# A change to a kernel

A Trainium2 kernel in raw Bass. Each change is traced through the code before it is run; then its result is given, and at the end why.

## The inputs

From the reference program:

~~~python
D_MODEL = 2048
BATCH = 1
SEQ = 512
DEPTH = 1
CHUNK = 64
D_MIX = D_MODEL
ATTN_WIDTH = D_MIX // 2
SSD_WIDTH = D_MIX - ATTN_WIDTH
ATTN_HEAD_DIM = 128
ATTN_Q_HEADS = ATTN_WIDTH // ATTN_HEAD_DIM
ATTN_KV_HEADS = 2
ROPE_THETA = 500000.0
ROPE_PARTIAL_DIV = 4
IDX_HEADS = 16
IDX_HEAD_DIM = 64
IDX_TOPK_MAX = 256
Q_BLOCK = 128
SSD_HEAD_DIM = 64
SSD_HEADS = SSD_WIDTH // SSD_HEAD_DIM
SSD_GROUPS = 4
SSD_HEADS_PER_GROUP = SSD_HEADS // SSD_GROUPS
SSD_STATE = 128
SSD_CONV = 4
SSD_CHUNK = CHUNK
SSD_XBC_WIDTH = SSD_WIDTH + 2 * SSD_GROUPS * SSD_STATE
DEEPNORM_ALPHA = (2.0 * DEPTH) ** 0.25
DEEPNORM_BETA = (8.0 * DEPTH) ** -0.25
LN_EPS = 1e-5
RMS_EPS = 1e-5
IN_WIDTHS = (
    ATTN_Q_HEADS * ATTN_HEAD_DIM,
    ATTN_KV_HEADS * ATTN_HEAD_DIM,
    ATTN_KV_HEADS * ATTN_HEAD_DIM,
    ATTN_WIDTH,
    IDX_HEADS * IDX_HEAD_DIM,
    IDX_HEAD_DIM,
    IDX_HEADS,
    SSD_WIDTH,
    SSD_XBC_WIDTH,
    SSD_HEADS,
)
IN_TOTAL = sum(IN_WIDTHS)
VALUE_COL = 2
def setup_inputs(seed=0):
    out = dict(first_inputs(seed))
    for name, value in second_inputs(seed + 1).items():
        if name != "x":
            out[name + "_2"] = value
    return out
def setup_inputs(seed=0):
    import zlib
    import numpy as np
    out = dict(_drawn_inputs(seed))
    spreads = {}
    factors = {'conv_b': 7.585,
     'ln_b': 3.834,
     'norm1_g_2': 5.291,
     'gm_norm_g_2': 8.0,
     'gm_bs_2': 4.269,
     'q_norm_g_2': 8.0,
     'k_norm_g_2': 8.0,
     'out_norm_g_2': 6.091,
     'norm2_g_2': 4.954,
     'b_group_2': 8.0,
     'b_route_2': 8.0}
    for name, (base, spread) in spreads.items():
        noise = np.random.default_rng([zlib.crc32(name.encode()), seed]).standard_normal(out[name].shape)
        drawn = base * np.exp(spread * noise) if base else spread * noise
        out[name] = __import__('jax').numpy.asarray(drawn.astype(out[name].dtype))
    for name, factor in factors.items():
        out[name] = (out[name] * factor).astype(out[name].dtype)
    return out
~~~

## The kernel

This version passes the check below. Parts that the changes do not touch are left out, as marked.

~~~python
import concourse.bass as bass
from concourse import mybir
from contextlib import ExitStack
import numpy as np
F32 = mybir.dt.float32
I32 = mybir.dt.int32
ALU = mybir.AluOpType
ACT = mybir.ActivationFunctionType
AX = mybir.AxisListType
P = 128
S = 512
D = 2048
TT = S // P
KD = D // P
BLK = 64
# ... lines 16 to 22 stand in the diff
QH, KVH, DH = 8, 2, 128
# ... lines 24 to 31 left out
def host_constants():
# ... lines 33 to 43 left out
    parts = {
# ... lines 45 to 53 left out
        "thresholds": np.broadcast_to((np.arange(8) * BLK).astype(np.float32)[None, :], (P, 8)),
# ... lines 55 to 60 stand in the diff
        "own32": (np.arange(32)[None, :] == p % 32),
    }
    at, cols, out = 0, {}, []
    for name, a in parts.items():
        a = np.ascontiguousarray(a).astype(np.float32)
        cols[name] = (at, at + a.shape[1])
# ... lines 67 to 69 left out
CONST, COLS = host_constants()
# ... lines 71 to 73 left out
    def do(self, ins, sem=None, value=None):
        if sem is None:
            self.n += 1
            ins.then_inc(self.own, 1)
            self.last = (self.own, self.n)
        else:
            if value is None:
                value = self.counts[sem.name] = self.counts.get(sem.name, 0) + 1
            ins.then_inc(sem, 1)
            self.last = (sem, value)
    def settle(self):
        self.eng.wait_ge(*self.last)
def program(nc, a, out):
    ctx = ExitStack()
    with ctx:
        def sb(name, shape, dt=F32):
            return ctx.enter_context(nc.sbuf_tensor(name, shape, dt))
        sems = {}
        def sem(name):
            if name not in sems:
                sems[name] = ctx.enter_context(nc.semaphore(name))
            return sems[name]
        RX = sb("RX", [P, 8192])
        RH = sb("RH", [P, 8192])
        RM = sb("RM", [P, 8192])
        RW = sb("RW", [P, 8192])
        RA = sb("RA", [P, 10240])
        RG = sb("RG", [P, 6144])
        cst = sb("cst", [P, CONST.shape[1]])
        C = {k: cst[:, i:j] for k, (i, j) in COLS.items()}
        ident = C["ident"]
        ps = [ctx.enter_context(nc.psum_tensor(f"bank{i}", [P, 512], F32)) for i in range(8)]
        X = RX[:, :].rearrange("p (k t) -> p k t", k=KD)
        H = RH[:, :].rearrange("p (t d) -> p t d", t=TT)
# ... lines 108 to 161 left out
        gate2 = RA[:, 7680:8704]
# ... lines 163 to 172 left out
        xgT = [RG[:, 4096 + 1024 * u:4096 + 1024 * (u + 1)].rearrange("p (j h s) -> p j h s", j=8, h=2) for u in range(2)]
        yb = [RA[:, 1024 * u:1024 * u + 1024] for u in range(2)]
        xmul = RA[:, 4096:5120].rearrange("p (j h s) -> p j h s", j=8, h=2)
# ... lines 176 to 189 stand in the diff
        dtb = sb("dtb", [P, 16])
        alog = sb("alog", [P, 16])
        dsk = sb("dsk", [P, 16])
        packrow = sb("packrow", [108, P])
# ... lines 194 to 215 left out
        MV = sb("MV", [P, 6, KD])
# ... lines 217 to 235 left out
        pg = sb("pg", [P, TT])
# ... lines 237 to 239 left out
        o2 = RA[:, 6480:6512].rearrange("p (t e) -> p t e", t=TT)
# ... lines 241 to 248 stand in the diff
        E12 = RA[:, 6512:6768].rearrange("p (k t e) -> p k t e", k=2, t=TT)
        prod = RA[:, 7200:7456].rearrange("p (k t e) -> p k t e", k=2, t=TT)
        cnt = RA[:, 7456:7680].rearrange("p (e n) -> p e n", n=7)
        passed = RA[:, 6144:6200].rearrange("p (m n) -> p m n", n=7)
        over_of = RA[0:1, 8704:8704 + NOVER * NE].rearrange("p (b e) -> p b e", e=NE)
        spent = [x[:, :, :].rearrange("p t h -> p (t h)") for x in (dt_, dtA, nacum, tot)]
        nbk, bend = spent[2][:, 0:NE], spent[2][:, NE:2 * NE]
        rank_, full64, slot, blk = (spent[3][:, 8 * n:8 * n + 8] for n in range(4))
        twin, dyn, upto_e, held = (RA[:, b:b + NE] for b in (7344, 7376, 7408, 7200))
        later = spent[3][:, 32:64]
        per_e = RA[:, 7232:7328].rearrange("p (v e) -> p v e", v=3)
# ... lines 260 to 283 stand in the diff
        chunks += [("z", w_in, C_Z + 512 * i, 512, 16, True) for i in range(2)]
# ... lines 285 to 303 left out
        def plan(key, b):
            use[key] = (b, times[b])
            times[b] += 1
# ... lines 307 to 418 left out
        for n, stage in enumerate(STAGES):
# ... lines 420 to 435 left out
            if n == 1:
                plan("LT", 7)
                for tt in range(TT):
                    for q in range(2):
                        plan(("hS", tt, q), 4 + (2 * tt + q) % 3)
# ... lines 441 to 447 stand in the diff
            b, n = use[key]
            eng.wait_ge(bank_full[b], n + 1)
            return ps[b]
        def freed(key):
            b, n = use[key]
            return bank_free[b], n + 1
# ... lines 454 to 461 left out
# ... lines 462 to 475 stand in the diff
        OVER_PIECES = ((10, 11, 12, 13, 0, 1), (2, 3, 4, 5, 6, 7))
        in_static = [len(range(s, 6 * NE, PIECES)) for s in range(PIECES)]
        block = ctx.enter_context(nc.Block())
        def bcast_row(row):
            return row.partition_broadcast(P)
        @block.sync
        def _(sp):
# ... lines 483 to 513 left out
            expert_at = [None]
            def expert_piece(n):
                pos, which = divmod(n, 6)
# ... lines 517 to 519 left out
            for c, q in loads:
                kind, w, col, width, kk, _ = chunks[c]
# ... lines 522 to 542 left out
                if n == 1:
                    sp.wait_ge(x_landed, 16 * TT)
                    rest = slice(ident_cols.stop, None)
                    sp.dma_start(cst[:, rest], a["const"][:, rest]).then_inc(sem("const_landed"), 16)
                if n == 4:
                    for dst, src in SMALL[1:]:
                        sp.dma_start(dst, src).then_inc(small_landed, 16)
            last_in = [max(m for m in range(len(loads)) if m % 4 == s) for s in range(4)]
            sp.wait_ge(slot_free, max(last_in[0:2]) + 1)
            expert_piece(6)
            expert_piece(7)
            sp.wait_ge(slot_free, max(last_in[2:4]) + 1)
            expert_piece(8)
            expert_piece(9)
            sp.wait_ge(slot_free, len(loads))
            expert_piece(10)
            expert_piece(11)
            sp.wait_ge(sem("xn_stored"), 16 * TT)
            expert_piece(12)
            expert_piece(13)
            for n in range(PIECES, 6 * NE):
                pos, which = divmod(n - PIECES, 6)
                done = last_block[pos] + 1
                if which in (GATE0, UP0):
                    sp.wait_ge(sem("half_up"), done)
                if which in (GATE1, UP1):
                    sp.wait_ge(sem("up_done"), done)
                if which == DOWN0:
                    sp.wait_ge(sem("half_down"), done)
                if which == DOWN1:
                    sp.wait_ge(sem("down_done"), done)
# ... lines 574 to 581 stand in the diff
            with sp.Fori(0, NOVER // 2) as i:
                with sp.If(i * 2 < over):
                    for u in range(2):
                        e = sp.value_load(blki[0:1, bass.ds(i * 2 + u, 1)], min_val=0, max_val=NE - 1)
                        at = OVER_PIECES[u]
                        sp.wait_ge(sem("half_up"), i * 2 + (NST - 1 + u))
                        sp.dma_start(pieces[at[GATE0]], wgv[0][e]).then_inc(sem(f"piece{at[GATE0]}"), 16)
                        sp.dma_start(pieces[at[UP0]], wuv[0][e]).then_inc(sem(f"piece{at[UP0]}"), 16)
                        sp.wait_ge(sem("up_done"), i * 2 + (NST - 1 + u))
                        sp.dma_start(pieces[at[GATE1]], wgv[1][e]).then_inc(sem(f"piece{at[GATE1]}"), 16)
                        sp.dma_start(pieces[at[UP1]], wuv[1][e]).then_inc(sem(f"piece{at[UP1]}"), 16)
# ... lines 593 to 602 stand in the diff
# ... lines 603 to 608 left out
            for s in range(6 * KD):
# ... lines 610 to 628 left out
                pool.dma_start(mring[:, s % 2, :], wm[:, kt, v * D:(v + 1) * D]).then_inc(mod_landed[s % 2], 16)
# ... lines 630 to 633 left out
            for h in range(2):
                part = slice(1024 * h, 1024 * h + 1024)
# ... lines 636 to 675 stand in the diff
            def claim(key):
                b, n = use[key]
                if n:
                    pe.wait_ge(bank_free[b], n)
                return ps[b]
            def full(ins, key):
                ins.then_inc(bank_full[use[key][0]], 1)
                last[0] = (bank_full[use[key][0]], use[key][1] + 1)
# ... lines 684 to 897 left out
            def route_first():
                bk = claim("LT")
                pe.wait_ge(sem("router_folded"), 1)
                for k in range(8):
                    pe.wait_ge(*freed(("hR", k)))
                    lo = 64 * (k % 2)
                    ins = nc.tensor.matmul(bk[lo:lo + 36, :], WR[:, k, :], XP[:, k, :], start=k < 2, stop=False, skip_group_check=True)
                ins.then_inc(sem("first_routed"), 1)
            def route_rows(tt):
# ... lines 907 to 909 left out
                for j in range(8):
                    lo = 64 * (j % 2)
# ... lines 912 to 943 left out
            def index_scores(part):
                pe.wait_ge(sem("index_turned"), 1)
                for m in part:
                    hd, i = IX[m]
                    bk = claim(("IX", i, hd))
                    lo, nk = 64 * (hd % 2), (i + 1) * P
# ... lines 950 to 996 left out
            bk = claim("rank")
            pe.wait_ge(sem("choice_ready"), 1)
            nc.tensor.matmul(bk[:, 0:P], C["before"], EM.rearrange("p t e -> p (t e)"), start=True, stop=False, skip_group_check=True)
            for s in range(TT):
# ... lines 1001 to 1012 stand in the diff
                    pe.wait_ge(sem("t_taken"), taken)
                for j in range(8):
                    ins = nc.tensor.transpose(ps[j // 4][:, (j % 4) * P:(j % 4 + 1) * P], xgx[w][:, j, :], ident)
# ... lines 1016 to 1034 left out
            for b in range(NST):
                u, pos = b % 2, BLOCKS[b][0]
                pe.wait_ge(sem("xt_ready"), b + 1)
                if b:
                    pe.wait_ge(sem("gu_copied"), b)
                for h in range(2):
# ... lines 1041 to 1046 stand in the diff
                turn_gu(u)
# ... lines 1048 to 1054 left out
            pe.wait_ge(sem("over_known"), 1)
            over = pe.value_load(nbi[0:1, 0:1], min_val=0, max_val=NOVER - 1)
            with pe.Fori(0, NOVER // 2) as i:
                with pe.If(i * 2 < over):
                    for u in range(2):
                        at = OVER_PIECES[u]
                        pe.wait_ge(sem("xt_ready"), i * 2 + (NST + u + 1))
# ... lines 1062 to 1077 left out
        def _(act):
# ... lines 1079 to 1106 left out
            def work(c):
# ... lines 1108 to 1145 left out
                if kind in ("small", "q", "kv", "qi", "va", "q2", "k2", "ua"):
                    st.settle()
                    act.sem_inc(sem("copied"), 1)
                if kind in ("q2", "k2"):
                    act.wait_ge(sem("mean_ready"), ("q2", "k2").index(kind) + 1)
                    fn(rs[:, 0:16], rs[:, 0:16], ACT.Sqrt, sem("root_ready"))
            def square_part(i, j):
# ... lines 1153 to 1155 left out
                act.sem_inc(sem("part_squared"), 1)
            def take_rows(tt):
                key = ("hS", tt, 0)
                bk = filled(act, key)
                if tt >= 2:
                    act.wait_ge(sem("rows_routed"), tt - 1)
                fn(XS[tt % 2][:, 0:4, :], bk[:, :].rearrange("p (j t) -> p j t", j=4), ACT.Copy, *freed(key))
            def store_row(tt):
                act.dma_start(xn2_d[tt * P:(tt + 1) * P, :], XNs[tt]).then_inc(sem("xn_stored"), 16)
            def root_row(tt):
                act.wait_ge(sem("row_mean"), tt + 1)
                fn(rs[:, 16 + tt:17 + tt], rs[:, 16 + tt:17 + tt], ACT.Sqrt, sem("row_root"))
            def scale_row(tt):
# ... lines 1169 to 1174 left out
            def last_rows():
# ... lines 1176 to 1191 left out
                act.wait_ge(sem("row_scaled"), 1)
# ... lines 1193 to 1198 stand in the diff
                        hd, i = IX[m]
# ... lines 1200 to 1209 left out
            def load_steps(i):
# ... lines 1211 to 1217 stand in the diff
                fn(sqj, Z[:, c, g * 256:(g + 1) * 256], ACT.Square, accum_out=ss[:, i:i + 1])
                st.settle()
                act.sem_inc(sem("ms_summed"), 1)
            def ssd_first():
                act.wait_ge(sem("cum_ready"), 1)
                fn(eac[:, :, :], nacum[:, :, :], ACT.Exp, scale=-1.0)
                fn(cdec[:, :, :], tot[:, :, :], ACT.Exp)
                fn(dec[:, :, :], dec[:, :, :], ACT.Exp, sem("cum_exp"))
                fn(packrow[0:64, :], filled(act, "rows")[0:64, 0:P], ACT.Copy, *freed("rows"), scale=-1.0)
                act.wait_ge(*freed("rows"))
                act.dma_start(rows_d, packrow[0:64, :]).then_inc(sem("rows_stored"), 16)
                key = ("T", first["small"], 0)
                fn(kiT, filled(act, key)[:, :], ACT.Copy, *freed(key))
                act.wait_ge(sem("rows_stored"), 16)
                for i in range(3):
                    load_steps(i)
            def ssd_last():
                for i in range(16):
# ... lines 1236 to 1270 left out
            def weigh(h):
# ... lines 1272 to 1279 left out
                act.sem_inc(sem("a_ready"), 1)
# ... lines 1281 to 1289 left out
                fn(rs[:, 0:16], rs[:, 0:16], ACT.Sqrt, sem("root_ready"))
            def store_gates():
                act.wait_ge(sem("mod_out"), 6)
                for n, v in enumerate((2, 5)):
                    act.dma_start(gates_d[n].rearrange("(p k) -> p k", k=KD), MV[:, v, :]).then_inc(sem("gate_stored"), 16)
            def gated2():
                act.wait_ge(sem("mean_ready"), 4)
                fn(rs[:, 0:16], rs[:, 0:16], ACT.Sqrt, sem("root_ready"))
                for g in range(4):
                    take_head(4 + g)
                for half in range(2):
                    act.dma_start(gate2[64 * half:64 * half + 64, :], gates_d[1, 1024 * half:1024 * half + 1024].partition_broadcast(64)).then_inc(sem("gate2_landed"), 16)
            def stage(n):
                for c in STAGES[n]:
# ... lines 1304 to 1321 left out
                    if c == SB_AT + 1:
                        soften(3)
                        head_root(2)
                        take_head(2)
                        weigh(3)
                        act.wait_ge(sem("gate_stored"), 32)
                        act.dma_start(gate, bcast_row(gates_d[0])).then_inc(sem("gate_landed"), 16)
                        head_root(3)
                        take_head(3)
                        work(c)
# ... lines 1332 to 1420 left out
            fn(e2v[:, :], e2v[:, :], ACT.Exp, sem("pair_exp"))
            def copy_gu(u):
                nc.scalar.activation(GUs[u], ps[2][:, 0:256], ACT.Copy).then_inc(sem("gu_copied"), 1)
            def silu_gate(u):
                nc.scalar.activation(SGt[u], ps[3][:, 0:256].rearrange("p (m x s) -> p m x s", m=2, x=2)[:, :, 0, :], ACT.Silu).then_inc(sem("silu_gate"), 1)
# ... lines 1426 to 1430 left out
            act.wait_ge(sem("over_known"), 1)
            over = act.value_load(nbi[0:1, 0:1], min_val=0, max_val=NOVER - 1)
            with act.Fori(0, NOVER // 2) as i:
                with act.If(i * 2 < over):
                    for u in range(2):
                        act.wait_ge(sem("up_done"), i * 2 + (NST + u + 1))
                        copy_gu(u)
# ... lines 1438 to 1450 stand in the diff
            v = nc.vector
            st = Steps(dve, sem("dve_done"))
            def tt_(dst, x, y, op, s=None, n=None):
                st.do(v.tensor_tensor(dst, x, y, op), s, n)
            def ts(dst, x, s1, s2, op0, op1=None, s=None, n=None):
                if op1 is None:
                    st.do(v.tensor_scalar(dst, x, s1, None, op0), s, n)
                else:
                    st.do(v.tensor_scalar(dst, x, s1, s2, op0, op1), s, n)
            def stt(dst, x, sc, y, op0, op1, s=None, n=None):
                st.do(v.scalar_tensor_tensor(out=dst, in0=x, scalar=sc, in1=y, op0=op0, op1=op1), s, n)
            def per(x, shape):
                return x.unsqueeze(len(x.shape)).to_broadcast(shape)
# ... lines 1464 to 1624 left out
            def work(c):
# ... lines 1626 to 1660 left out
                elif kind == "out":
                    if i == 0:
                        dve.wait_ge(x_landed, 32 * TT)
                    for tt in range(TT):
                        key = ("P", c, tt)
                        part = H[:, tt, i * 512:(i + 1) * 512]
# ... lines 1667 to 1689 left out
            def add_part(c, tt):
                key = ("P", c, tt)
                cols = slice((c - first["out2"]) * 512, (c - first["out2"] + 1) * 512)
                tt_(gtmp, filled(dve, key)[:, :], gate[:, cols], ALU.mult, *freed(key))
                dve.wait_ge(*freed(key))
                part = H[:, tt, cols]
# ... lines 1696 to 1716 left out
            def last_rows(c):
# ... lines 1718 to 1730 left out
                ts(XNs[3], H[:, 3, :], rs[:, 19:20], None, ALU.mult, s=sem("row_scaled"))
                st.do(v.tensor_copy(LTs[64:100, :], filled(dve, "LT")[64:100, :]), sem("logits_dve"))
            def heads(x, n=64):
# ... lines 1734 to 1740 stand in the diff
                dve.sem_inc(sem("clamped"), 1)
            def middle(i):
# ... lines 1743 to 1748 left out
                dve.sem_inc(sem("decay_ready"), 1)
            def back(i):
                c, g = divmod(i, SG)
                cols = slice(g * 256, (g + 1) * 256)
# ... lines 1753 to 1841 left out
            def softplus(h):
# ... lines 1843 to 1845 left out
                for j in range(4):
                    part = tri(SPall, j)[:, 0:P]
# ... lines 1848 to 2010 left out
            tt_(e2v[:, :], e2v[:, :], e1v[:, :], ALU.subtract, sem("pair_in"))
            for E, o in ((E1, o1), (E2, o2)):
                for g in range(NG):
                    tt_(E[:, :, 8 * g:8 * g + 8], o[:, :, :], oh[:, :, g:g + 1].to_broadcast([P, TT, 8]), ALU.mult)
# ... lines 2015 to 2029 stand in the diff
            st.settle()
            st.do(v.tensor_tensor_scan(upto_e, C["ones"][:, 0:NE], twin, 0.0, ALU.mult, ALU.add))
            st.do(v.tensor_reduce(full64[:, :], passed, AX.X, ALU.add))
# ... lines 2033 to 2051 left out
            tt_(per_e[:, 0], per_e[:, 0], twin, ALU.mult)
            stt(dyn, dyn, NST - 1.0, twin, ALU.add, ALU.subtract)
            st.settle()
# ... lines 2055 to 2116 stand in the diff
            def take_turned(w, taken):
                for n in range(2):
                    part = slice(4 * n, 4 * n + 4)
                    ins = v.tensor_tensor(xmul[:, part], ps[n][:, :].rearrange("p (j h s) -> p j h s", j=4, h=2),
                                          per(by_chunk(G2[:, :])[:, part], [P, 4, 2, BLK]), ALU.mult)
                ins.then_inc(sem("t_taken"), 1)
                dve.wait_ge(sem("t_taken"), taken)
                v.tensor_tensor(xgT[w], xmul, per(by_chunk(MV[:, 3, :]), [P, 8, 2, BLK]), ALU.add).then_inc(sem("xt_ready"), 1)
# ... lines 2125 to 2139 stand in the diff
                if b:
                    dve.wait_ge(sem("up_done"), b)
# ... lines 2142 to 2149 stand in the diff
                    for u in range(2):
                        dve.wait_ge(sem("silu_gate"), i * 2 + (NST + u + 1))
                        hidden(u)
                        dve.wait_ge(sem("t_done"), i * 2 + (NST + u + 2))
# ... lines 2154 to 2167 stand in the diff
        "w_gate_2", "w_up_2", "w_down_2"]
# ... lines 2169 to 2183 left out
~~~

## The check

Each version is built for the chip and then run in the instruction-level simulator with its race detector on. The run must end, and the outputs must be finite and agree with the reference within bounds. A version can fail by a data race, a semaphore race, a deadlock, NaN or inf, wrong values, a read of memory that it has not written, or a refusal by the build. The simulator fills memory that was never written with NaN and refuses most reads of bytes that still belong to an earlier tile.

## Change 1, to the kernel above

~~~diff
--- before.py
+++ after.py
@@ -16,7 +16,6 @@
 NE, NG, EPG, DE = 32, 4, 8, 256
 NOVER = 16
 KEPT, TWINS = 3, 2
-TWIN_AT = (10, 18)
 NST = NE + TWINS
 NCOL = NST + NOVER + 2
 PIECES = 14
@@ -55,6 +54,7 @@
         "block_no": np.broadcast_to(np.arange(BLK, dtype=np.float32)[None, :], (P, BLK)),
         "pick_no": (tok[:, None, :] + np.array([1.0, 1.0 + S])[None, :, None]).reshape(P, 2 * TT),
         "half_off": p // BLK - 2.0,
+        "row_no": p,
         "nowhere": 4.0 * S * 8 + 2.0 * p,
         "rank4": np.broadcast_to((4.0 - np.arange(4))[None, :], (P, 4)),
         "rank8": np.broadcast_to((8.0 - np.arange(8))[None, :], (P, 8)),
@@ -176,14 +176,13 @@
         GUs = [RA[:, 5632 + 256 * u:5888 + 256 * u] for u in range(2)]
         SGt = [RA[:, 5120 + 128 * u:5248 + 128 * u].rearrange("p (m s) -> p m s", m=2) for u in range(2)]
         hb = [RA[:, 5376 + 128 * u:5504 + 128 * u].rearrange("p (m s) -> p m s", m=2) for u in range(2)]
-        picked = [[r[:, 4096 * k + 2048 * (t % 2):4096 * k + 2048 * (t % 2) + 2048] for k in range(2)] for r in (RX, RW) for t in range(2)]
         Hh = RH[:, :].rearrange("p (t h q j) -> p t h j q", t=TT, h=2, j=8)
         XP = RM[:, 4096:8192].rearrange("p (k t) -> p k t", k=8)
         XS = [RA[:, b:b + 1024].rearrange("p (j t) -> p j t", j=8) for b in (6144, 8704)]
         XNs = [RA[:, 0:2048], RA[:, 4096:6144], RM[:, 4096:6144], RM[:, 6144:8192]]
         LTs = RA[:, 9728:10240]
         OS = RA[:, 8704:9728].rearrange("p (m s) -> p m s", m=8)
-        BV = RA[:, 9728:9728 + 8 * NCOL].rearrange("p (m b) -> p m b", m=8)
+        BVW = RG[:, 5120:5120 + 16 * NCOL].rearrange("p (m v b) -> p m v b", m=8, v=2)
         SM = sb("SM", [P, TT, 96])
         flat = SM[:, :, :].rearrange("p t e -> p (t e)")
         t1, Gm = flat[:, 0:256], flat[:, 256:384]
@@ -241,8 +240,6 @@
         tmx = sb("tmx", [P, TT])
         e1v = sb("e1v", [P, TT])
         e2v = sb("e2v", [P, TT])
-        wa = sb("wa", [P, TT])
-        wb = sb("wb", [P, TT])
         E1 = RA[:, 6512:6640].rearrange("p (t e) -> p t e", t=TT)
         E2 = RA[:, 6640:6768].rearrange("p (t e) -> p t e", t=TT)
         EM = RA[:, 6768:6896].rearrange("p (t e) -> p t e", t=TT)
@@ -260,24 +257,25 @@
         dots = RG[:, 4096:4864].rearrange("p (v m e) -> p v m e", v=3, e=NE)
         E8 = RA[:, 6512:6768].rearrange("p (m e) -> p m e", e=NE)
         dot = RG[:, 4864:4888].rearrange("p (v m) -> p v m", v=3)
-        perm_of = RG[0:1, 5120:6144].rearrange("p (b e) -> p b e", e=NE)
-        permf = RG[0:1, 4928:4960]
-        permi = sb("permi", [1, NE], I32)
+        perm_of, permf = RG[:, 4928:4960], RG[:, 4960:4961]
+        permi = sb("permi", [P, 1], I32)
+        BV0 = RA[:, 10144:10144 + 8 * KEPT].rearrange("p (m b) -> p m b", m=8)
         fsc = RA[:, 6200:6200 + NCOL]
         fgo = RA[:, 6260:6260 + NCOL]
         gi = spent[0][:, 0:NCOL].bitcast(I32)
-        si = spent[1][:, 0:NCOL].bitcast(I32)
+        slot_w = spent[1][:, 0:NCOL]
+        wab = sb("wab", [P, 2 * TT])
         blke = RA[0:1, 9216:9216 + NOVER]
         blki = sb("blki", [1, NOVER], I32)
         nbi = sb("nbi", [1, 1], I32)
         IDX = [sb(f"IDX{u}", [P, 1], I32) for u in range(2)]
         ODX = [sb(f"ODX{u}", [P, 1], I32) for u in range(2)]
+        WDX = [sb(f"WDX{u}", [P, 1]) for u in range(2)]
         rows_d = nc.dram_tensor("rows_d", (TT * 16, P), F32, kind="Internal").ap()
         gates_d = nc.dram_tensor("gates_d", (2, D), F32, kind="Internal").ap()
         xn2_d = nc.dram_tensor("xn2_d", (S, D), F32, kind="Internal").ap()
         go_d = nc.dram_tensor("go_d", (P, NOVER + 2), I32, kind="Internal").ap()
-        back_d = nc.dram_tensor("back_d", (P, NOVER + 2), I32, kind="Internal").ap()
-        ys_d = nc.dram_tensor("ys_d", (2 * S, D), F32, kind="Internal").ap()
+        slot_w_d = nc.dram_tensor("slot_w_d", (P, NOVER + 2), F32, kind="Internal").ap()
         w_in, w_out, w_in2, w_out2 = a["w_in"][0], a["w_out"][0], a["w_in_2"][0], a["w_out_2"][0]
         chunks = [("xbc", w_in, C_XBC + 512 * i, 512, 16, False) for i in range(4)]
         chunks += [("small", w_in, None, 96, 16, True)]
@@ -441,7 +439,8 @@
                 for x in range(2):
                     plan(("LTT", x), 4 + x)
                 plan("rank", 6)
-                plan("slots", 4)
+                plan("slots0", 5)
+                plan("slots", 6)
         bank_full = [sem(f"bank_full{i}") for i in range(8)]
         bank_free = [sem(f"bank_free{i}") for i in range(8)]
         def filled(eng, key):
@@ -462,14 +461,11 @@
         SMALL = []
         N_SMALL = 23
         LAST_OUT, FIRST_IN = first["out"] + 3, first["q2"]
-        STREAM = [e for e in range(NE) if not KEPT <= e < KEPT + TWINS]
-        for k in range(TWINS):
-            STREAM.insert(TWIN_AT[k], KEPT + k)
         BLOCKS = []
-        for pos, col in enumerate(STREAM):
-            BLOCKS.append((pos, col))
-            if KEPT <= col < KEPT + TWINS:
-                BLOCKS.append((pos, NE + col - KEPT))
+        for pos in range(NE):
+            BLOCKS.append((pos, pos))
+            if KEPT <= pos < KEPT + TWINS:
+                BLOCKS.append((pos, NE + pos - KEPT))
         last_block = {pos: n for n, (pos, col) in enumerate(BLOCKS)}
         def column(n):
             return BLOCKS[n][1] if n < NST else n
@@ -574,8 +570,7 @@
                 if n == 6 * KEPT:
                     sp.wait_ge(sem("order_known"), 1)
                 if n >= 6 * KEPT and n % 6 == 0:
-                    col = STREAM[n // 6]
-                    expert_at[0] = sp.value_load(permi[0:1, col:col + 1], min_val=0, max_val=NE - 1)
+                    expert_at[0] = sp.value_load(permi[n // 6:n // 6 + 1, 0:1], min_val=0, max_val=NE - 1)
                 expert_piece(n)
             sp.wait_ge(sem("over_known"), 1)
             over = sp.value_load(nbi[0:1, 0:1], min_val=0, max_val=NOVER - 1)
@@ -593,10 +588,6 @@
                         sp.wait_ge(sem("down_done"), i * 2 + (NST - 1 + u))
                         sp.dma_start(pieces[at[DOWN0]], wdv[0][e]).then_inc(sem(f"piece{at[DOWN0]}"), 16)
                         sp.dma_start(pieces[at[DOWN1]], wdv[1][e]).then_inc(sem(f"piece{at[DOWN1]}"), 16)
-            sp.wait_ge(sem("scattered"), 1)
-            for tt in range(TT):
-                for k in range(2):
-                    sp.dma_start(picked[tt][k], ys_d[k * S + tt * P:k * S + (tt + 1) * P, :]).then_inc(sem(f"rows_landed{tt}"), 16)
         @block.gpsimd
         def _(pool):
             st = Steps(pool, sem("pool_done"))
@@ -636,40 +627,46 @@
                 pool.dma_start(WR[:, 8 * h:8 * h + 8, 0:4], a["w_group_2"][0, part].rearrange("(q j) n -> q j n", j=8)).then_inc(sem("router_landed"), 16)
                 pool.dma_start(WR[:, 8 * h:8 * h + 8, 4:36], a["w_route_2"][0, part].rearrange("(q j) n -> q j n", j=8)).then_inc(sem("router_landed"), 16)
             xn2_rows = xn2_d.rearrange("t (h d) -> (t h) d", h=2)
-            ys_rows = ys_d.rearrange("t (h d) -> (t h) d", h=2)
+            out_rows = out[0].rearrange("t (h d) -> (t h) d", h=2)
             def gather(w, index):
                 pool.indirect_dma_start(out=xg[w], out_offset=None, in_=xn2_rows, in_offset=bass.IndirectOffsetOnAxis(ap=index, axis=0),
                                         bounds_check=2 * S - 1, oob_is_err=False).then_inc(sem(f"xg_landed{w}"), 16)
             def scatter(w, index):
-                pool.indirect_dma_start(out=ys_rows, out_offset=bass.IndirectOffsetOnAxis(ap=index, axis=0), in_=yb[w], in_offset=None,
-                                        bounds_check=4 * S - 1, oob_is_err=False).then_inc(sem(f"y_stored{w}"), 16)
+                pool.indirect_dma_start(out=out_rows, out_offset=bass.IndirectOffsetOnAxis(ap=index, axis=0), in_=yb[w], in_offset=None,
+                                        bounds_check=2 * S - 1, oob_is_err=False, compute_op=ALU.add).then_inc(sem("y_added"), 16)
             pool.wait_ge(sem("xg_zero"), 2)
             pool.wait_ge(sem("xn_stored"), 16 * TT)
-            pool.wait_ge(sem("tables_ready"), 1)
+            pool.wait_ge(sem("first_tables"), 1)
             gather(0, gi[:, 0:1])
             gather(1, gi[:, 1:2])
-            pool.dma_start(go_d, gi[:, NST:NCOL]).then_inc(sem("over_stored"), 16)
-            pool.dma_start(back_d, si[:, NST:NCOL]).then_inc(sem("over_stored"), 16)
             for b in range(NST):
+                if b == 1:
+                    pool.wait_ge(sem("tables_ready"), 1)
+                    pool.dma_start(go_d, gi[:, NST:NCOL]).then_inc(sem("over_stored"), 16)
+                    pool.dma_start(slot_w_d, slot_w[:, NST:NCOL]).then_inc(sem("over_stored"), 16)
                 pool.wait_ge(sem("t_done"), b + 1)
                 gather(b % 2, gi[:, column(b + 2):column(b + 2) + 1])
                 pool.wait_ge(sem("y_taken"), b + 1)
-                scatter(b % 2, si[:, column(b):column(b) + 1])
+                if b == 0:
+                    pool.wait_ge(sem("out_stored"), 16 * TT)
+                if b:
+                    pool.wait_ge(sem("y_added"), 16 * b)
+                scatter(b % 2, gi[:, column(b):column(b) + 1])
             pool.wait_ge(sem("over_stored"), 32)
             pool.wait_ge(sem("over_known"), 1)
             over = pool.value_load(nbi[0:1, 0:1], min_val=0, max_val=NOVER - 1)
             with pool.Fori(0, NOVER // 2) as i:
                 with pool.If(i * 2 < over):
                     for u in range(2):
-                        pool.dma_start(IDX[u][:, :], go_d[:, bass.ds(i * 2 + (u + 2), 1)], allow_slow_non_contiguous=True).then_inc(sem(f"id_landed{u}"), 16)
-                        pool.dma_start(ODX[u][:, :], back_d[:, bass.ds(i * 2 + u, 1)], allow_slow_non_contiguous=True).then_inc(sem(f"od_landed{u}"), 16)
+                        pool.dma_start(IDX[u][:, :], go_d[:, bass.ds(i * 2 + (u + 2), 1)], allow_slow_non_contiguous=True).then_inc(sem(f"index_landed{u}"), 16)
+                        pool.dma_start(ODX[u][:, :], go_d[:, bass.ds(i * 2 + u, 1)], allow_slow_non_contiguous=True).then_inc(sem(f"index_landed{u}"), 16)
+                        pool.dma_start(WDX[u][:, :], slot_w_d[:, bass.ds(i * 2 + u, 1)], allow_slow_non_contiguous=True).then_inc(sem(f"index_landed{u}"), 16)
                         pool.wait_ge(sem("t_done"), i * 2 + (NST + 1 + u))
-                        pool.wait_ge(sem(f"id_landed{u}"), i * 16 + 16)
+                        pool.wait_ge(sem(f"index_landed{u}"), i * 48 + 48)
                         pool.sem_inc(sem("pool_passed"), 1)
                         gather(u, IDX[u][:, 0:1])
                         pool.wait_ge(sem("y_taken"), i * 2 + (NST + 1 + u))
-                        pool.wait_ge(sem(f"od_landed{u}"), i * 16 + 16)
-                        pool.sem_inc(sem("pool_passed"), 1)
+                        pool.wait_ge(sem("y_added"), i * 32 + 16 * (NST + u))
                         scatter(u, ODX[u][:, 0:1])
         @block.tensor
         def _(pe):
@@ -1001,12 +998,18 @@
                 ins = nc.tensor.matmul(bk[:, (s + 1) * NE:P + NE].rearrange("p (t e) -> p t e", e=NE), C["ones"],
                                        EM[:, s, :].unsqueeze(1).to_broadcast([P, TT - s, NE]), start=False, stop=s == TT - 1, skip_group_check=True)
             full(ins, "rank")
-            bk = claim("slots")
-            pe.wait_ge(sem("onehots_ready"), 1)
+            bk = claim("slots0")
+            pe.wait_ge(sem("first_onehots"), 1)
             for m in range(8):
-                ins = nc.tensor.matmul(bk[:, 0:NCOL], OS[:, m, :], BV[:, m, :], start=m == 0, stop=m == 7)
-            full(ins, "slots")
-            pe.wait_ge(sem("tables_ready"), 1)
+                ins = nc.tensor.matmul(bk[:, 0:KEPT], OS[:, m, :], BV0[:, m, :], start=m == 0, stop=m == 7)
+            full(ins, "slots0")
+            pe.wait_ge(sem("first_tables"), 1)
+            def slots():
+                bk = claim("slots")
+                pe.wait_ge(sem("onehots_ready"), 1)
+                for m in range(8):
+                    ins = nc.tensor.matmul(bk[:, 0:2 * NCOL], OS[:, m, :], BVW[:, m].rearrange("p v b -> p (v b)"), start=m == 0, stop=m == 7)
+                full(ins, "slots")
             def turn(w, landed, taken):
                 pe.wait_ge(sem(f"xg_landed{w}"), landed)
                 if taken is not None:
@@ -1041,6 +1044,8 @@
                     landed(6 * pos + 2 * h)
                     landed(6 * pos + 2 * h + 1)
                     gate_up(u, h, half_in(6 * pos + 2 * h), half_in(6 * pos + 2 * h + 1))
+                if b == 0:
+                    slots()
                 pe.wait_ge(sem("gu_copied"), b + 1)
                 if b:
                     pe.wait_ge(sem("h_ready"), b)
@@ -1193,6 +1198,8 @@
                 store_row(3)
                 for u in range(2):
                     fn(xg[u], C["ones"][:, 0:1].to_broadcast([P, 1024]), ACT.Copy, sem("xg_zero"), scale=0.0)
+                for tt in range(TT):
+                    act.dma_start(out[0, tt * P:(tt + 1) * P, :], H[:, tt, :]).then_inc(sem("out_stored"), 16)
             def index_relu(c):
                 for kt in range(KD):
                     for m in INDEX_AT.get((c, kt), ()):
@@ -1211,7 +1218,7 @@
                 if i >= 3:
                     filled(act, ("Y", i - 3))
                 act.dma_start(Mt[i % 3].rearrange("p r l -> p (r l)"),
-                              rows_d[4 * i:4 * i + 4, :].rearrange("h l -> (h l)").partition_broadcast(P)).then_inc(sem(f"rows_landed{i % 3}"), 16)
+                              rows_d[4 * i:4 * i + 4, :].rearrange("h l -> (h l)").partition_broadcast(P)).then_inc(sem(f"steps_landed{i % 3}"), 16)
             def squares(i):
                 c, g = divmod(i, SG)
                 act.wait_ge(sem("gate_done"), c + 1)
@@ -1438,13 +1445,9 @@
                         act.wait_ge(sem("gu_turned"), i * 2 + (NST + u + 1))
                         silu_gate(u)
             pairs = (over + 1) // 2
+            act.wait_ge(sem("y_added"), pairs * 32 + 16 * NST)
             for u in range(2):
-                act.wait_ge(sem(f"y_stored{u}"), pairs * 16 + 8 * NST)
                 act.wait_ge(sem(f"xg_landed{u}"), pairs * 16 + (8 * NST + 16))
-            act.sem_inc(sem("scattered"), 1)
-            for tt in range(TT):
-                act.wait_ge(sem("out_ready"), tt + 1)
-                act.dma_start(out[0, tt * P:(tt + 1) * P, :], H[:, tt, :]).then_inc(sem("out_stored"), 16)
             act.wait_ge(sem("out_stored"), 16 * TT)
         @block.vector
         def _(dve):
@@ -1734,7 +1737,7 @@
                 return x.rearrange("p (h e) -> p h e", e=n)
             def clamp(i):
                 c, g = divmod(i, SG)
-                dve.wait_ge(sem(f"rows_landed{i % 3}"), 16 * (i // 3 + 1))
+                dve.wait_ge(sem(f"steps_landed{i % 3}"), 16 * (i // 3 + 1))
                 for r in range(SR):
                     st.do(v.tensor_scalar(Mt[i % 3][:, r, :], Mt[i % 3][:, r, :], nacum[:, c, 4 * g + r:4 * g + r + 1], 0.0, ALU.add, ALU.min))
                 st.settle()
@@ -2015,15 +2018,33 @@
             st.settle()
             tt_(EM[:, :, :], E1[:, :, :], E2[:, :, :], ALU.add, sem("choice_ready"))
             ts(later, C["block_no"][:, 0:NE], KEPT - 0.5, None, ALU.is_gt)
+            dve.wait_ge(*freed(("LTT", 0)))
+            tt_(BV0, E8[:, :, 0:KEPT], per(C["pick_no"], [P, 8, KEPT]), ALU.mult)
             bk = filled(dve, "rank")
             ranks = bk[:, 0:P].rearrange("p (t e) -> p t e", t=TT)
             st.settle()
             tt_(prod, E12, ranks.unsqueeze(1).to_broadcast([P, 2, TT, NE]), ALU.mult)
+            st.settle()
+            st.do(v.tensor_reduce(rank_[:, :].rearrange("p (k t) -> p k t", k=2), prod, AX.X, ALU.add))
+            st.settle()
+            spots = OS.rearrange("p m (h s) -> p m h s", h=2)
+            spot_no = C["block_no"].unsqueeze(1).unsqueeze(1).to_broadcast([P, 8, 2, BLK])
+            tt_(spots, rank_[:, :].unsqueeze(2).unsqueeze(2).to_broadcast([P, 8, 2, BLK]), spot_no, ALU.is_equal, sem("first_onehots"))
             tt_(cnt, per(bk[:, P:P + NE], [P, NE, 7]), C["thresholds"][:, 1:8].unsqueeze(1).to_broadcast([P, NE, 7]), ALU.is_gt, *freed("rank"))
             dve.wait_ge(*freed("rank"))
             st.settle()
-            st.do(v.tensor_reduce(rank_[:, :].rearrange("p (k t) -> p k t", k=2), prod, AX.X, ALU.add))
             st.do(v.tensor_reduce(nbk[:, :], cnt, AX.X, ALU.add))
+            def index_columns(found, key, lo, hi):
+                cols = slice(lo, hi)
+                ts(fsc[:, cols], found, 0.0, C["nowhere"], ALU.is_equal, ALU.mult)
+                ts(fgo[:, cols], found, S + 0.5, -2.0 * S, ALU.is_gt, ALU.mult)
+                st.settle()
+                stt(fsc[:, cols], found, 2.0, fsc[:, cols], ALU.mult, ALU.add, *freed(key))
+                dve.wait_ge(*freed(key))
+                stt(gi[:, cols], fsc[:, cols], C["half_off"], fgo[:, cols], ALU.add, ALU.add)
+                st.settle()
+            index_columns(filled(dve, "slots0")[:, 0:KEPT], "slots0", 0, KEPT)
+            dve.sem_inc(sem("first_tables"), 1)
             st.settle()
             tt_(passed, per(rank_[:, :], [P, 8, 7]), C["thresholds"][:, 1:8].unsqueeze(1).to_broadcast([P, 8, 7]), ALU.is_ge)
             stt(twin, nbk, 1.0, later, ALU.min, ALU.mult)
@@ -2055,62 +2076,12 @@
             tt_(per_e[:, 0], per_e[:, 0], held, ALU.add)
             st.settle()
             tt_(per_e[:, 1], dyn, per_e[:, 0], ALU.subtract)
-            tt_(OS.rearrange("p m (h s) -> p m h s", h=2), slot[:, :].unsqueeze(2).unsqueeze(2).to_broadcast([P, 8, 2, BLK]),
-                C["block_no"].unsqueeze(1).unsqueeze(1).to_broadcast([P, 8, 2, BLK]), ALU.is_equal)
+            tt_(spots, slot[:, :].unsqueeze(2).unsqueeze(2).to_broadcast([P, 8, 2, BLK]), spot_no, ALU.is_equal)
             st.settle()
             tt_(dots, E8.unsqueeze(1).to_broadcast([P, 3, 8, NE]), per_e.unsqueeze(2).to_broadcast([P, 3, 8, NE]), ALU.mult)
             st.settle()
             st.do(v.tensor_reduce(dot, dots, AX.X, ALU.add))
             st.settle()
-            stt(blk[:, :], full64[:, :], 1.0, dot[:, 2], ALU.is_equal, ALU.mult)
-            tt_(dot[:, 1], dot[:, 1], full64[:, :], ALU.add)
-            st.settle()
-            tt_(blk[:, :], blk[:, :], dot[:, 1], ALU.add)
-            st.settle()
-            stt(blk[:, :], full64[:, :], 1.0, blk[:, :], ALU.min, ALU.mult)
-            st.settle()
-            tt_(blk[:, :], blk[:, :], dot[:, 0], ALU.add)
-            st.settle()
-            tt_(BV, per(blk[:, :], [P, 8, NCOL]), C["block_no"][:, 0:NCOL].unsqueeze(1).to_broadcast([P, 8, NCOL]), ALU.is_equal)
-            st.settle()
-            tt_(BV, BV, per(C["pick_no"], [P, 8, NCOL]), ALU.mult, sem("onehots_ready"))
-            bk = filled(dve, "slots")
-            ts(fsc, bk[:, 0:NCOL], 0.0, C["nowhere"], ALU.is_equal, ALU.mult)
-            ts(fgo, bk[:, 0:NCOL], S + 0.5, -2.0 * S, ALU.is_gt, ALU.mult)
-            st.settle()
-            stt(fsc, bk[:, 0:NCOL], 2.0, fsc, ALU.mult, ALU.add, *freed("slots"))
-            dve.wait_ge(*freed("slots"))
-            stt(gi[:, :], fsc, C["half_off"], fgo, ALU.add, ALU.add)
-            ts(si[:, :], fsc, C["half_off"], None, ALU.add)
-            st.settle()
-            dve.sem_inc(sem("tables_ready"), 1)
-            tt_(perm_of, per_e[0:1, 0].unsqueeze(1).to_broadcast([1, NE, NE]), per(C["block_no"][0:1, 0:NE], [1, NE, NE]), ALU.is_equal)
-            st.settle()
-            tt_(perm_of, perm_of, C["block_no"][0:1, 0:NE].unsqueeze(1).to_broadcast([1, NE, NE]), ALU.mult)
-            st.settle()
-            st.do(v.tensor_reduce(permf, perm_of, AX.X, ALU.add))
-            st.settle()
-            st.do(v.tensor_copy(permi[:, :], permf))
-            st.settle()
-            dve.sem_inc(sem("order_known"), 1)
-            tt_(over_of, bend[0:1, :].unsqueeze(1).to_broadcast([1, NOVER, NE]), per(C["block_no"][0:1, 0:NOVER], [1, NOVER, NE]), ALU.is_le)
-            st.settle()
-            st.do(v.tensor_reduce(blke[:, :], over_of, AX.X, ALU.add))
-            st.settle()
-            ts(blke[:, :], blke[:, :], NE - 1.0, None, ALU.min)
-            st.settle()
-            st.do(v.tensor_copy(blki[:, :], blke[:, :]))
-            st.do(v.tensor_copy(nbi[:, :], bend[0:1, NE - 1:NE]))
-            st.settle()
-            dve.sem_inc(sem("over_known"), 1)
-            dve.wait_ge(sem("pair_exp"), 1)
-            ts(wa[:, :], e2v[:, :], 1.0, None, ALU.add)
-            st.settle()
-            st.do(v.reciprocal(wa[:, :], wa[:, :]))
-            st.settle()
-            tt_(wa[:, :], wa[:, :], pg[:, :], ALU.mult)
-            st.settle()
-            tt_(wb[:, :], wa[:, :], e2v[:, :], ALU.mult)
             dve.wait_ge(sem("gate2_landed"), 32)
             def by_chunk(x):
                 return x.rearrange("p (h j) -> p j h", h=2)
@@ -2125,15 +2096,62 @@
             def hidden(u):
                 v.tensor_tensor(hb[u], SGt[u], ps[3][:, 0:256].rearrange("p (m x s) -> p m x s", m=2, x=2)[:, :, 1, :],
                                 ALU.mult).then_inc(sem("h_ready"), 1)
-            def take_y(u):
+            def take_y(u, weight):
                 for n in range(2):
                     part = slice(n * 512, (n + 1) * 512)
-                    ins = v.tensor_tensor(yb[u][:, part], ps[4 + n][:, :], gate2[:, part], ALU.mult)
+                    ins = v.scalar_tensor_tensor(out=yb[u][:, part], in0=ps[4 + n][:, :], scalar=weight, in1=gate2[:, part], op0=ALU.mult, op1=ALU.mult)
                 ins.then_inc(sem("y_taken"), 1)
             dve.wait_ge(sem("t_done"), 1)
             take_turned(0, 1)
+            stt(blk[:, :], full64[:, :], 1.0, dot[:, 2], ALU.is_equal, ALU.mult)
+            tt_(dot[:, 1], dot[:, 1], full64[:, :], ALU.add)
+            st.settle()
+            tt_(blk[:, :], blk[:, :], dot[:, 1], ALU.add)
+            st.settle()
+            stt(blk[:, :], full64[:, :], 1.0, blk[:, :], ALU.min, ALU.mult)
+            st.settle()
+            tt_(blk[:, :], blk[:, :], dot[:, 0], ALU.add)
+            st.settle()
+            eq, dest = BVW[:, :, 1], BVW[:, :, 0]
+            tt_(eq, per(blk[:, :], [P, 8, NCOL]), C["block_no"][:, 0:NCOL].unsqueeze(1).to_broadcast([P, 8, NCOL]), ALU.is_equal)
+            dve.wait_ge(sem("pair_exp"), 1)
+            wa, wb = wab[:, 0:TT], wab[:, TT:2 * TT]
+            ts(wa, e2v[:, :], 1.0, None, ALU.add)
+            st.settle()
+            st.do(v.reciprocal(wa, wa))
+            st.settle()
+            tt_(wa, wa, pg[:, :], ALU.mult)
+            tt_(dest, eq, per(C["pick_no"], [P, 8, NCOL]), ALU.mult)
+            st.settle()
+            tt_(wb, wa, e2v[:, :], ALU.mult)
+            st.settle()
+            tt_(eq, eq, per(wab[:, :], [P, 8, NCOL]), ALU.mult, sem("onehots_ready"))
+            stt(perm_of, per_e[:, 0], C["row_no"], C["block_no"][:, 0:NE], ALU.is_equal, ALU.mult)
+            st.settle()
+            st.do(v.tensor_reduce(permf, perm_of, AX.X, ALU.add))
+            st.settle()
+            st.do(v.tensor_copy(permi[:, :], permf))
+            st.settle()
+            dve.sem_inc(sem("order_known"), 1)
+            def overflow():
+                tt_(over_of, bend[0:1, :].unsqueeze(1).to_broadcast([1, NOVER, NE]), per(C["block_no"][0:1, 0:NOVER], [1, NOVER, NE]), ALU.is_le)
+                st.settle()
+                st.do(v.tensor_reduce(blke[:, :], over_of, AX.X, ALU.add))
+                st.settle()
+                ts(blke[:, :], blke[:, :], NE - 1.0, None, ALU.min)
+                st.settle()
+                st.do(v.tensor_copy(blki[:, :], blke[:, :]))
+                st.do(v.tensor_copy(nbi[:, :], bend[0:1, NE - 1:NE]))
+                st.settle()
+                dve.sem_inc(sem("over_known"), 1)
+            bk = filled(dve, "slots")
+            st.do(v.tensor_copy(slot_w, bk[:, NCOL:2 * NCOL]))
+            index_columns(bk[:, KEPT:NCOL], "slots", KEPT, NCOL)
+            dve.sem_inc(sem("tables_ready"), 1)
             for b in range(NST):
                 u = b % 2
+                if b == 3:
+                    overflow()
                 dve.wait_ge(sem("silu_gate"), b + 1)
                 hidden(u)
                 dve.wait_ge(sem("t_done"), b + 2)
@@ -2142,8 +2160,8 @@
                 take_turned(1 - u, b + 2)
                 dve.wait_ge(sem("down_done"), b + 1)
                 if b >= 2:
-                    dve.wait_ge(sem(f"y_stored{u}"), 16 * (b // 2))
-                take_y(u)
+                    dve.wait_ge(sem("y_added"), 16 * (b - 1))
+                take_y(u, slot_w[:, column(b):column(b) + 1])
             over = dve.value_load(nbi[0:1, 0:1], min_val=0, max_val=NOVER - 1)
             with dve.Fori(0, NOVER // 2) as i:
                 with dve.If(i * 2 < over):
@@ -2154,14 +2172,9 @@
                         dve.wait_ge(sem("up_done"), i * 2 + (NST + u))
                         take_turned(1 - u, i * 2 + (NST + u + 2))
                         dve.wait_ge(sem("down_done"), i * 2 + (NST + u + 1))
-                        dve.wait_ge(sem(f"y_stored{u}"), i * 16 + 8 * NST)
-                        take_y(u)
-            for tt in range(TT):
-                dve.wait_ge(sem(f"rows_landed{tt}"), 16 * (6, 5, 5, 0)[tt] + 32)
-                row = H[:, tt, :]
-                stt(row, picked[tt][0], wa[:, tt:tt + 1], row, ALU.mult, ALU.add)
-                st.settle()
-                stt(row, picked[tt][1], wb[:, tt:tt + 1], row, ALU.mult, ALU.add, s=sem("out_ready"))
+                        dve.wait_ge(sem("y_added"), i * 32 + 16 * (NST - 1 + u))
+                        dve.wait_ge(sem(f"index_landed{u}"), i * 48 + 48)
+                        take_y(u, WDX[u][:, 0:1])
 _INS = ["x", "w_in", "w_out", "conv_w", "conv_b", "dt_bias", "a_log", "d_skip", "ssd_norm_w", "ln_g", "ln_b", "c_2",
         "w_mod_2", "b_mod_2", "mod_layer_2", "norm1_g_2", "w_in_2", "gm_norm_g_2", "gm_ws_2", "gm_bs_2", "q_norm_g_2",
         "k_norm_g_2", "out_norm_g_2", "w_out_2", "norm2_g_2", "w_group_2", "b_group_2", "w_route_2", "b_route_2",
~~~

### Trace

1. Hunks in order.
 - `TWIN_AT` is removed and `row_no` added to the constants.
 - `picked` is removed. `BV` becomes `BVW`, RG columns 5120:5952 (16 * 52).
 - `wa`, `wb` tensors are removed. `perm_of`, `permf` move to RG 4928:4960 and 4960:4961, `permi` becomes [P, 1], `BV0` takes RA 10144:10168, and `slot_w`, `wab`, `WDX`, `slot_w_d` are new. `ys_d` and `back_d` go.
 - Plans: `slots0` on bank 5, `slots` on bank 6. `BLOCKS` now follows positions directly.
 - sync: the expert id is read from `permi[n // 6]`; the `picked` loads go.
 - gpsimd: gathers wait on `first_tables`; the scatter adds into `out`, on `y_added`; indices count on `index_landed`.
 - tensor: `slots0` comes first, and `slots()` follows gate/up of block 0.
 - scalar: `out` is stored early; `rows_landed` is renamed `steps_landed`; the tail waits on `y_added`.
 - vector: early first tables; the `blk`, weights, order and slots work moves behind `take_turned(0, 1)`; `overflow()` runs at b == 3; `take_y` takes a weight.

2. Block sequence. `BLOCKS` begins 0, 1, 2, 3, (3, 32), 4, (4, 33), 5 and has 34 entries. At b = 0 the pool gathers `column(2)` = 2, inside `KEPT` = 3, which `first_tables` covers. At b = 1 it gathers column 3 behind `tables_ready`. The last trip, b = 33, gathers `column(35)` = 35, below NCOL = 52. Writes to `gi` columns 3:52 do not touch columns 0:3, which earlier gathers may be reading. This closes.

3. Could early waits form a cycle? DVE waits for `slots`. PE issues `slots()` after `xt_ready` 1, given by `take_turned(0, 1)`, and after pieces 0 to 3, which belong to the kept experts and precede the `order_known` wait at n = 18. `onehots_ready` comes before `filled(dve, "slots")`. Of the table semaphores, the first gathers need only `first_tables`. No cycle.

4. PSUM. `slots0` uses bank 5. PE waits for `first_tables`, raised after DVE's last read of that bank, before going on to the block work. `slots` uses bank 6, 104 columns, which fits the 512 of one bank; rank was freed before. The printed block reads name banks 0 to 5 only. The gate/up and down matmul bodies are left out, so that side is not settled further.

5. Accumulating output. The Trainium skill (DMA: Bandwidth & Descriptors) says an accumulating DMA beside another access to the same bytes loses data unless the earlier semaphore is awaited, and that a repeated destination index within one DMA is unsafe. Block 0 waits `out_stored` 16 * TT, and block b waits `y_added` 16 * b, so each add follows the previous one. In the overflow pair i, u = 0 waits 32i + 16 * 34, exactly the 34 static adds plus 2i. Tokens in one expert block are distinct, and empty slots are sent out of range by `nowhere`. Accumulate is issued from GpSimd, as that page requires. This closes on the printed lines.

6. Reuse of `yb`. At b = 2 DVE waits `y_added` 16 * 1, so the scatter of block 0 has read `yb[0]`. At b = 33 it waits 16 * 32, covering block 31, the last user of `yb[1]`. In overflow, u = 0 waits 32i + 16 * 33, covering the block two before. `WDX[u]` is loaded after the previous pair's `y_taken` wait, and its reader waits `index_landed` 48i + 48. This closes.

7. `BVW` against `xgT[1]`. `xgT = [RG[:, 4096 + 1024 * u:4096 + 1024 * (u + 1)]...]` makes `xgT[1]` RG 5120:6144, which contains `BVW`. Its first write is `take_turned(1 - u, b + 2)` at b = 0, after DVE has passed `filled(dve, "slots")`, so the `slots` matmuls have finished reading. This closes.

8. What else lies in RG 4096:5120, which is `xgT[0]`? `dot` is RG 4864:4888, `perm_of` is 4928:4960, `permf` is 4960. All three are inside. `take_turned(0, 1)` ends with `v.tensor_tensor(xgT[w], xmul, ...)`, shape 8 * 2 * 64 = 1024 columns, so it overwrites all of 4096:5120.
 Before the change every read of `dot` and `permf` preceded that call. Now the order is `take_turned(0, 1)`, then `stt(blk[:, :], full64[:, :], 1.0, dot[:, 2], ...)`. The values in `dot` are lost.

9. Is the `dot` read at least ordered with the overwrite? The wait inside `take_turned`, `dve.wait_ge(sem("t_taken"), taken)`, precedes the `xgT` write; that write increments `xt_ready`, on which DVE does not wait. The next instruction reads RG 4880:4888. `take_turned` does not go through `st`, and no `settle` stands between. The VectorE page says the pipeline DRAIN does not make a same-engine read after write safe, so this is an unordered write and read of the same bytes.

10. Is there a cross-engine conflict too? PE passes `pe.wait_ge(sem("xt_ready"), b + 1)` with value 1 and starts gate/up for u = 0, whose stationary or moving data is the turned block in `xgT[0]` (the `gate_up` body is left out). DVE meanwhile runs `tt_(dot[:, 1], dot[:, 1], full64...)`, writing RG 4872:4880, then `stt(perm_of, ...)` and `tensor_reduce(permf, ...)`. None waits for PE. The first DVE wait on PE here is `filled(dve, "slots")`, after all these writes. Step 9 does not depend on that omitted body.

11. If the overlap were only reported as values, `blk` would be built from activations, so most slots would match no column and the result would be wrong. That consequence comes later than the unordered access.

12. Remaining places. `OS` is rewritten for the second one-hots after DVE has waited for `slots0`, so PE is done with the first set. `overflow()` writes RA 8704:9232 over `OS` only at b = 3, after `slots` is full. `BV0` lies in `LTs`; the reads of `LTs` are in omitted lines, apart from the wait `freed(("LTT", 0))`, so nothing is claimed there. The `row_no` scalar and `permi` rows match: row r of `permf` sums the expert whose position is r.

13. Weighing. The moved `dot` read directly behind the unawaited write of `xgT[0]` occurs on every schedule, and DVE's writes into `xgT[0]` beside PE's use of it follow. Both are unordered accesses to RG 4096:5120; wrong routing would be the later symptom. The forecast is a data race, with wrong values the second possibility.

Verdict before the run: it fails with a data race (chance of passing: 3 in 100).

### Result

The version failed with a data race.

~~~text
RaceCondition: Single-core race (core 0)
READ(RG) without proper synchronization with prior op WRITE(RG) which is DVE instruction #1100, but this READ is only synchronized with DVE instructions through #1099.
Prior Instruction I-11290 : DVE TensorTensor wait:S[t_taken]>=1 out=[dt.float32@RG_set+4096:[[6144, 128], [1, 1024]]] in=[dt.float32@RA_set+4096:[[10240, 128], [1, 1024]], dt.float32@MV_set+48:[[96, 128], [1, 8], [8, 2], [0, 64]]] op=AluOpType.add  update:S[xt_ready]++1
Current Instruction I-11291 : DVE TensorScalarPtr out=[dt.float32@tot_set+24:[[64, 128], [1, 8]]] in=[dt.float32@tot_set+8:[[64, 128], [1, 8]], 1, dt.float32@RG_set+4880:[[6144, 128], [1, 8]]] op0=AluOpType.is_equal reverse0=False op1=AluOpType.mult reverse1=False apply_transpose=False is_tensor_scalar_addr=False is_scalar_tensor_tensor=True is_tensor_tensor_scan=False negate_second_output=False  update:S[dve_done]++1
~~~

## Trying a fix

Steps 8 and 9 found it. Instruction #1100, I-11290, writes `xgT[0]` from RG 4096; I-11291 reads `dot[:, 2]` at RG 4880 knowing DVE only through #1099. Waiting would expose lost values in `dot`, and `perm_of` and `permf` are written into `xgT[0]` beside PE's use of it, so all three get room outside `xgT[0]`; RA 9728:10144, vacated by old `BV`, supplies it.

~~~diff
--- before.py
+++ after.py
@@ -257,6 +257,6 @@
         dots = RG[:, 4096:4864].rearrange("p (v m e) -> p v m e", v=3, e=NE)
         E8 = RA[:, 6512:6768].rearrange("p (m e) -> p m e", e=NE)
-        dot = RG[:, 4864:4888].rearrange("p (v m) -> p v m", v=3)
-        perm_of, permf = RG[:, 4928:4960], RG[:, 4960:4961]
+        dot = RA[:, 9728:9752].rearrange("p (v m) -> p v m", v=3)
+        perm_of, permf = RA[:, 9760:9792], RA[:, 9792:9793]
         permi = sb("permi", [P, 1], I32)
         BV0 = RA[:, 10144:10144 + 8 * KEPT].rearrange("p (m b) -> p m b", m=8)
~~~

The three views now end at RA 9793, below `BV0` at 10144 and above `OS`, which ends at 9728. `dot` is first written after DVE waits for `rank`, which follows the transposes that likely read `LTs`, so those bytes should be spent. `take_turned` touches none of them. The main risk is a later fault hidden so far, such as the early `BV0` write, a left-out user of the RA columns or a left-out wait on `pool_passed`. Chance of passing: 82 in 100.

The patched version passed the check.

The run confirms that the three views can live in RA 9728:9793; the patched version was not run on a chip. It cures the fault and keeps all of the change, with no wait added. That the transposes read `LTs` first was a guess at left-out lines, which the pass supports. The two changed lines ran together, so the run does not prove that the move of `perm_of` and `permf` was needed.

## Why change 1 failed

The rule is on the VectorE page of the Trainium skill: the DRAIN does not make a same-engine read-after-write safe. Before the change, program order with the `st.settle()` waits protected the values: each printed read of `dot` and `permf` came, and was waited for, before `take_turned(0, 1)`. A chip would be harmed either way: `dot` is overwritten, so `blk` comes from activations or from whatever the read catches (not run).

The trace in hindsight. The forecast was right. Steps 8 and 9 decided it, and both hold: the overlap of `dot` with `xgT[0]`, then the read with no wait before it.

The failing run settles step 9. It does not settle step 10, which rests on the omitted `gate_up` body for PE's read of `xgT[0]`; the patched version takes those DVE writes out of `xgT[0]` as well. The failing message says nothing of the orderings on `y_added` that steps 5 and 6 closed. The patched version keeps them unchanged and passed.

To carry over. When a change moves a call earlier past statements that read scratch space, expand each view to its columns and check whether the call's outputs cover that scratch. If they do and the old values are still needed, the scratch or the call's output needs other room, or the reads must come before the call: a wait on the call's last write orders the later read but does not bring the values back.
